# A change to a kernel

A Trainium2 kernel in raw Bass. Each change is traced through the code before it is run; then its result is given, and at the end why.

## The inputs

From the reference program:

~~~python
D_MODEL = 1024
BATCH = 1
SEQ = 1024
DEPTH = 1
DEC_BATCH = 1
DEC_SEQ = 64
PAST_LEN = 512
CHUNK = 64
Q_BLOCK = 128
H_FOX = 8
HD_FOX = 64
D_FOX = H_FOX * HD_FOX
D_CONV = 512
CONV_WIDTH = 31
CONV_STATE = CONV_WIDTH - 1
H_MEM = 4
HD_MEM = 128
D_MEM = H_MEM * HD_MEM
N_MEM = 256
N_BRANCH = 3
PEER_HEADS = 8
PEER_NKEYS = 128
PEER_N = PEER_NKEYS * PEER_NKEYS
PEER_DK = 256
PEER_TOPK = 16
PEER_TOK_BLOCK = 128
EPS = 1e-6
OFF_Q = 0
OFF_K = OFF_Q + D_FOX
OFF_V = OFF_K + D_FOX
OFF_F = OFF_V + D_FOX
OFF_GLU = OFF_F + H_FOX
OFF_MQ = OFF_GLU + 2 * D_CONV
OFF_G = OFF_MQ + D_MEM
IN_COLS = OFF_G + N_BRANCH * D_MODEL
kernel_name = 'fox_conformer_memory_peer_stream_step'
_drawn_inputs = setup_inputs
def setup_inputs(seed: int = 0) -> dict:
    key = jax.random.key(seed)
    ks = iter(jax.random.split(key, 40))
    def nrm(shape, scale):
        return jax.random.normal(next(ks), shape, jnp.float32) * scale
    def gain(shape):
        return 1.0 + nrm(shape, 0.05)
    L = DEPTH
    return {
        'x_prompt': nrm((BATCH, SEQ, D_MODEL), 1.0),
        'x_sample': nrm((DEC_BATCH, DEC_SEQ, D_MODEL), 1.0),
        'mem_prompt': nrm((BATCH, N_MEM, D_MODEL), 1.0),
        'cache_fox_k': nrm((L, DEC_BATCH, PAST_LEN, H_FOX, HD_FOX), 1.0),
        'cache_fox_v': nrm((L, DEC_BATCH, PAST_LEN, H_FOX, HD_FOX), 1.0),
        'cache_fox_logf': jax.nn.log_sigmoid(2.5 + nrm((L, DEC_BATCH, PAST_LEN, H_FOX), 0.5)),
        'cache_conv': nrm((L, DEC_BATCH, CONV_STATE, D_CONV), 0.5),
        'cache_mem_k': nrm((L, DEC_BATCH, N_MEM, H_MEM, HD_MEM), 1.0),
        'cache_mem_v': nrm((L, DEC_BATCH, N_MEM, H_MEM, HD_MEM), 1.0),
        'norm1_w': gain((L, D_MODEL)),
        'w_in': nrm((L, D_MODEL, IN_COLS), D_MODEL ** -0.5),
        'b_forget': 2.5 + nrm((L, H_FOX), 0.5),
        'fox_q_norm': gain((L, HD_FOX)),
        'fox_k_norm': gain((L, HD_FOX)),
        'w_fox_o': nrm((L, D_FOX, D_MODEL), D_FOX ** -0.5),
        'w_dw': nrm((L, CONV_WIDTH, D_CONV), CONV_WIDTH ** -0.5),
        'b_dw': nrm((L, D_CONV), 0.02),
        'conv_ln_w': gain((L, D_CONV)),
        'conv_ln_b': nrm((L, D_CONV), 0.02),
        'w_conv_o': nrm((L, D_CONV, D_MODEL), D_CONV ** -0.5),
        'mem_norm_w': gain((L, D_MODEL)),
        'w_mem_kv': nrm((L, D_MODEL, 2 * D_MEM), D_MODEL ** -0.5),
        'mem_q_norm': gain((L, HD_MEM)),
        'mem_k_norm': gain((L, HD_MEM)),
        'w_mem_o': nrm((L, D_MEM, D_MODEL), D_MEM ** -0.5),
        'w_out': nrm((L, D_MODEL, D_MODEL), D_MODEL ** -0.5),
        'norm2_w': gain((L, D_MODEL)),
        'peer_w_q': nrm((L, D_MODEL, PEER_HEADS * PEER_DK), D_MODEL ** -0.5),
        'peer_keys1': nrm((L, PEER_HEADS, PEER_NKEYS, PEER_DK // 2), (PEER_DK // 2) ** -0.5),
        'peer_keys2': nrm((L, PEER_HEADS, PEER_NKEYS, PEER_DK // 2), (PEER_DK // 2) ** -0.5),
        'peer_u': nrm((L, PEER_N, D_MODEL), D_MODEL ** -0.5),
        'peer_v': nrm((L, PEER_N, D_MODEL), 0.3),
    }
def setup_inputs(seed=0):
    import zlib
    import numpy as np
    out = dict(_drawn_inputs(seed))
    spreads = {}
    factors = {'cache_fox_logf': 21.532,
     'fox_q_norm': 4.113,
     'b_dw': 2.803,
     'conv_ln_b': 4.258,
     'mem_q_norm': 7.335}
    for name, (base, spread) in spreads.items():
        noise = np.random.default_rng([zlib.crc32(name.encode()), seed]).standard_normal(out[name].shape)
        drawn = base * np.exp(spread * noise) if base else spread * noise
        out[name] = __import__('jax').numpy.asarray(drawn.astype(out[name].dtype))
    for name, factor in factors.items():
        out[name] = (out[name] * factor).astype(out[name].dtype)
    return out
~~~

## The kernel

This version passes the check below. Parts that the changes do not touch are left out, as marked.

~~~python
from contextlib import ExitStack
import concourse.bass as bass
from concourse import mybir
F32 = mybir.dt.float32
F32R = mybir.dt.float32r
U32 = mybir.dt.uint32
BF16 = mybir.dt.bfloat16
ALU = mybir.AluOpType
ACT = mybir.ActivationFunctionType
AX = mybir.AxisListType.X
P = 128
D = 1024
KC = D // P
# ... lines 14 to 23 left out
CT = DC // P
CW = 31
HIST = CW - 1
NH, NK, TOPK = 8, 128, 16
# ... lines 28 to 34 left out
S0 = 1
# ... lines 36 to 40 left out
        self.eng, self.sem, self.n = eng, sem, 0
# ... lines 42 to 65 left out
    def sem(self, name, start=S0):
        sem = self.nc.alloc_semaphore(name=f"{self.tag}_{name}")
# ... lines 68 to 72 left out
        engines = (nc.sync, nc.scalar, nc.gpsimd, nc.vector, nc.tensor)
        for sem in self.started:
# ... lines 75 to 128 left out
        before = groups[:i]
# ... lines 130 to 135 left out
def front(nc, io, scr, c, first_head):
# ... lines 137 to 139 left out
    last = {name: max(g.i for g in groups if g.chunk == name) for name in IN_CHUNKS + ("f",)}
    column = {"q": 0, "k": HF * DF, "v": 2 * HF * DF, "ga": C_GLU, "gb": C_GLU + DC, "mq": C_MQ}
    ROW_RING = 3
    with Phase(nc, "front") as p:
# ... lines 144 to 162 left out
        stage, stage_low = p.sb("turned", [P, 2, CT, P]), p.sb("turned_lower", [P, CT, P])
# ... lines 164 to 202 left out
        CACHED = PAST // P + MEMS
# ... lines 204 to 240 left out
        with nc.Block() as block:
            @block.sync
            def _(sp):
# ... lines 244 to 282 left out
                def store_turned(ti, dst, n, low=None):
                    sp.wait_ge(s_turnk, S0 + ti + 1)
                    done = c.stored if ti >= CACHED + len(norm_groups) - 2 else s_tout[ti % 2]
                    if low is not None:
                        for k in range(2):
                            sp.dma_start(dst[k::2].rearrange("h d t -> d h t"), stage[k * DF:(k + 1) * DF, ti % 2, :, 0:n]).then_inc(s_tout[ti % 2], 16)
# ... lines 289 to 291 left out
                    else:
                        for k in range(2):
                            sp.dma_start(dst[2 * k:2 * k + 2].rearrange("h d t -> d h t"), stage[:, ti % 2, 2 * k:2 * k + 2, 0:n]).then_inc(done, 16)
# ... lines 295 to 540 left out
            def _(act):
# ... lines 542 to 575 left out
                def take(g):
# ... lines 577 to 592 left out
                    elif g.kind == "copy":
# ... lines 594 to 596 left out
                        act.activation(kept[0:g.rows, r % ROW_RING, :], pC[0:g.rows, bank, :], ACT.Copy).then_inc(s_kept, 1)
                    elif g.kind == "ga":
# ... lines 599 to 602 left out
                        act.activation(aT[:, g.j, at:at + n], pC[:, bank, 0:n], ACT.Copy).then_inc(s_kept, 1)
# ... lines 604 to 615 left out
                def upper_w(ci, pieces):
                    act.wait_ge(s_group, S0 + last[IN_CHUNKS[ci - 2]] + 1)
                    for k in pieces:
                        act.wait_ge(s_raw[k], S0 + 16 * (ci + 1))
                        act.activation(wh[ci % 2][:, k, :], raw[:, k, :], ACT.Copy).then_inc(s_wu, 1)
# ... lines 621 to 661 left out
            def _(dve):
# ... lines 663 to 714 left out
                def lower_turned(ti, n, gain=None):
# ... lines 716 to 719 left out
                    if gain is None:
                        dve.tensor_tensor(lower_of(ti)[:, :, 0:n], src, stage[:, ti % 2, :, 0:n], ALU.subtract).then_inc(s_low, 1)
                    else:
                        dve.scalar_tensor_tensor(lower_of(ti)[:, :, 0:n], src, gain, stage[:, ti % 2, :, 0:n], ALU.mult, ALU.subtract).then_inc(s_low, 1)
# ... lines 724 to 885 left out
        self.first, self.last = self.tile in (0, 4, SAMPLE), self.tile in (3, 7, SAMPLE)
# ... lines 887 to 907 left out
        before = units[:u.n]
# ... lines 909 to 944 left out
def attention(nc, io, scr, c, late):
# ... lines 946 to 948 left out
    with Phase(nc, "attn") as p:
# ... lines 950 to 953 left out
        S, T, O = p.banks("scores", 4), p.banks("turned", 2), p.banks("out", 2)
# ... lines 955 to 967 left out
        with nc.Block() as block:
            @block.sync
            def _(sp):
# ... lines 971 to 975 left out
                def load(head):
                    b = head % 2
                    if head >= 2:
                        sp.wait_ge(s_scores, S0 + (NT + 1) * (head - 1))
                    if head == 0:
                        sp.sem_inc(s_in[b], 16 * HEAD_LOADS)
                    elif head < HF:
                        load_head(sp, scr, bufs.heads[b], head, s_in[b])
                    else:
                        h = head - HF
                        if h == 0:
                            sp.wait_ge(c.stored, 16 * LAST_STORES)
                        sp.dma_start(qT[b][:], scr["mqT"][h, :, 0:SEQ + SAM]).then_inc(s_in[b], 16)
                        sp.dma_start(kT[b][:, 0:NMEM], scr["mkT"][0, h]).then_inc(s_in[b], 16)
                        sp.dma_start(kT[b][:, NMEM:2 * NMEM], scr["mkT"][1, h]).then_inc(s_in[b], 16)
                    if head >= 2:
                        sp.wait_ge(s_sums, S0 + 3 * (head - 1))
                    if head < HF:
                        sp.dma_start(v[b][:, 0:NT, 0:DF], v_p[head]).then_inc(s_v[b], 16)
                        sp.dma_start(v[b][:, NT:NT + n_past, 0:DF], v_c[head]).then_inc(s_v[b], 16)
                        sp.dma_start(v[b][0:SAM, NT + n_past, 0:DF], v_s[head]).then_inc(s_v[b], 16)
                    else:
                        sp.dma_start(v[b][:, 0:NMEM // P, :], m_p[h]).then_inc(s_v[b], 16)
                        sp.dma_start(v[b][:, NMEM // P:2 * NMEM // P, :], m_c[h]).then_inc(s_v[b], 16)
# ... lines 1000 to 1018 left out
            def _(pe):
                def scores(u):
# ... lines 1021 to 1070 left out
            def _(act):
# ... lines 1072 to 1081 left out
                def keep(u):
                    act.wait_ge(s_sums, S0 + max(0, u.span - 2))
                    for k, (g, blocks) in enumerate(zip(u.group, u.groups)):
                        keys = blocks[0][1]
                        act.wait_ge(s_turn, S0 + g + 1)
                        act.activation(pT[u.part][0:keys, 4 * k:4 * k + len(blocks), u.col:u.col + u.rows],
                                       T[0:keys, g % 2, :].rearrange("p (k t) -> p k t", t=P)[:, 0:len(blocks), 0:u.rows],
                                       ACT.Copy).then_inc(s_kept, 1)
                def scaled(u):
                    k = u.col_at
                    act.wait_ge(s_inv, S0 + u.n + 1)
                    act.activation(rows_of(u), rows_of(u), ACT.Copy, scale=inv[0:u.rows, k:k + 1]).then_inc(s_scaled, 1)
# ... lines 1094 to 1147 left out
AHEAD_ROWS = 16
# ... lines 1149 to 1155 left out
NE = NT - 1
SHORT = 3
TABLED = range(SHORT + 1, NE + 1)
FIRST_TABLED = TABLED[0]
TILE_STEPS = NH * TOPK
SHORT_START, GATHER_END = TILE_STEPS * SHORT, TILE_STEPS * SHORT + TILE_STEPS // 2
STEPS = GATHER_END + TILE_STEPS * len(TABLED)
HEADS = NH * (NE + 1)
FIRST_KEPT = 4
TABLE_COLS = len(TABLED) * P
HALF_TILES = 2 * len(TABLED)
TABLE_RING, STAGE_BLOCKS = 3, 4
# ... lines 1168 to 1172 left out
HEAD_AT = [R - R % NH + (R + NH // 2) % NH if R // NH == 1 else R for R in range(HEADS)]
# ... lines 1174 to 1180 left out
def tile_of(n):
    return min(n // TILE_STEPS if n < GATHER_END else (n + TILE_STEPS // 2) // TILE_STEPS, NE)
# ... lines 1183 to 1217 left out
FRONT_UNITS, FRONT_STEPS = HEADS - FIRST_KEPT + 1, (AHEAD_ROWS, 150)
AFTER_BLOCK = (2, 68)
TABLE_UNITS, TABLE_STEPS = 2 * NK + 1, (150, 390)
PICK_STEPS = {t: (398, 444) if t == FIRST_TABLED else (tile_start(t - 1) + 4, tile_start(t) - 2) for t in TABLED}
LANE_ROUTES = 11
ROUTE_SPANS = ((3, 28, 16, 16), (4, LANE_ROUTES, 28, 144), (LANE_ROUTES, NH * (FIRST_TABLED + 2), 144, 440)) + tuple(
    (NH * t, NH * (t + 1), tile_start(t - 2) + 12, tile_start(t - 1) - 4) for t in TABLED[2:])
# ... lines 1225 to 1227 left out
        for R in range(first, end):
# ... lines 1229 to 1239 left out
def route_step(R, piece):
    return ROUTED_AT[R][piece]
class Weights:
    def __init__(self, phase, name, source):
# ... lines 1244 to 1251 stand in the diff
class TableBuffers:
    def __init__(self, nc, lent):
        sb = lambda name, shape, dt=F32: lent.sb(f"table_{name}", shape, dt)
        T = len(TABLED)
# ... lines 1256 to 1260 left out
        self.hh = sb("h_T_upper", [P, KC, TABLE_COLS], F32R)
        self.kept = sb("second_scores_kept", [P, NK, KEPT_TOKENS[1]])
        self.keys = sb("keys", [P, T, 2, P], BF16)
        self.row, self.ident = sb("row", [P, NK]), sb("identity", [P, P], BF16)
        self.diag = [sb(f"diag{k}", [P, P]) for k in range(DIAGS)]
        self.less_lane, self.one = sb("less_lane", [P, 1]), sb("one", [P, 1])
# ... lines 1267 to 1275 stand in the diff
            self.hot = [one(f"hot{b}", [P, PICK, P]) for b in range(2)]
            self.apart, self.masked = one("apart", [P, PICK * P], BF16), one("masked", [P, PICK, NK])
            self.first_keys, self.picked = one("first_keys", [P, P]), one("picked", [P, P])
            self.wt, self.gl = one("weights", [P, T, P]), one("gelu", [P, P])
            self.scores = [first_scores, one("second_scores", [P, NK, P // 2])]
class OpeningBuffers:
    def __init__(self, nc, lent):
# ... lines 1283 to 1286 left out
        with Lent(nc, "right") as first:
            one = lambda name, shape: first.sb(f"open_{name}", shape)
            self.convT, self.gates, self.m = one("conv_T", [P, CT, P]), one("gates", [P, GATES]), one("merged", [P, D])
            self.mT, self.gain = one("merged_T", [P, KC, P]), one("gain", [P, D])
# ... lines 1291 to 1295 left out
class Late:
    def __init__(self, nc, io, p, first_head):
# ... lines 1298 to 1345 left out
        self.w_q = [Weights(p, "w_q_low", io["peer_w_q"][0][:, 0:half]), w_q_high]
OPEN_U, OPEN_V, GATED_RING, CONV_RING = 3, 3, 3, 4
LENT_U, LENT_V, LENT_UNTIL = 2, 3, (74, 62)
OPEN_STEPS = TILE_STEPS + AHEAD_ROWS
OPEN_LAG, OPEN_WEIGHTS = 11, 8
PAIRS = (1, 2, 0)
UNITS_OPEN = len(PAIRS) * NT
# ... lines 1353 to 1357 left out
    places, uses, last = [], [0] * (own + lent), {}
# ... lines 1359 to 1362 left out
        last[b] = n
# ... lines 1364 to 1379 left out
def opening(nc, io, scr, c, L, p, banks):
# ... lines 1381 to 1398 left out
    s_mturn, s_mT, s_outp, s_x2, s_sq, s_root, s_inv = (p.sem(n) for n in (
        "merged_turned", "mergedT_kept", "out_projected", "x2_summed", "x2_squares", "x2_root", "x2_scale"))
    s_h2, s_hturn, s_hT, s_place = (p.sem(n) for n in ("h2_normed", "h2_turned", "h2T_kept", "h2_in_psum"))
    s_q, s_qk, s_qt, s_qtk, s_sc = (p.sem(n) for n in ("q", "q_kept", "q_turned", "qT_kept", "side_scores"))
    s_route, s_eb, s_ex, s_done, s_inve, s_gate = (p.sem(n) for n in ("route_step", "exp_bias", "exps", "routed", "exp_scale", "gates"))
    s_u, s_v = p.sems("u_gathered", OPEN_U + LENT_U, start=0), p.sems("v_gathered", OPEN_V + LENT_V, start=0)
    s_dot, s_gelu, s_wt, s_vsum = (p.sem(n) for n in ("dots", "gelu", "weights", "vector_sums"))
    s_ulog, s_sig, s_uprod, s_mult, s_add, s_mst = (p.sem("unit_logits"), p.sem("unit_gates"), p.sem("unit_products"), p.sem("products_gated"),
# ... lines 1407 to 1432 left out
    def sync(sp):
# ... lines 1434 to 1464 left out
        L.w_out.load(sp)
# ... lines 1466 to 1468 left out
        sp.wait_ge(s_q, S0 + 2)
# ... lines 1470 to 1474 left out
        for j in range(9, 12):
            sp.wait_ge(s_q, S0 + 2 * (j - 7))
            load_chunk(j)
        def load_first_merged(sp):
            last = next(u for u in reversed(range(UNITS_OPEN)) if unit(u)[1] == 2)
            sp.wait_ge(s_uprod, S0 + 2 * UNITS_OPEN)
            for g in (2 * last, 2 * last + 1):
                sp.wait_ge(s_mst[g % GATED_RING], S0 + 16 * (g // GATED_RING + 1))
            sp.dma_start(L.h2_next[:], scr["m"][1]).then_inc(L.s_m, 16)
        for u in range(UNITS_OPEN):
            t, rows = unit(u)[1:]
# ... lines 1486 to 1496 stand in the diff
            if u + 1 == NT:
                sp.wait_ge(s_uprod, S0 + 2 * NT)
                for k in range(2, CONV_RING):
                    load_conv(NT + k)
            if NT < u + 1 < UNITS_OPEN and u > NT:
                sp.wait_ge(s_add, S0 + 2 * (u - NT))
            if NT <= u + 1 < UNITS_OPEN:
# ... lines 1504 to 1507 left out
            if u + 1 == UNITS_OPEN:
                load_first_merged(sp)
            for h in range(2):
# ... lines 1511 to 1517 left out
                if u + 1 == UNITS_OPEN:
                    sp.dma_start(scr["m"][t - 1, rows:P, cols], O.gated[ring][0:rows, :]).then_inc(s_mst[ring], 16)
        for g in range(2 * UNITS_OPEN - GATED_RING, 2 * UNITS_OPEN):
            extra = sum(k % GATED_RING == g % GATED_RING for k in range(2 * UNITS_OPEN - 2, 2 * UNITS_OPEN))
            sp.wait_ge(s_mst[g % GATED_RING], S0 + 16 * (g // GATED_RING + 1 + extra))
        sp.wait_ge(s_vsum, S0 + TILE_STEPS)
        sp.dma_start(io["y_prompt"][0, 0:P, :], x2[:]).then_inc(s_yout, 16)
    def gpsimd(pool):
        pool.iota(places[:], pattern=[[1 << KEY_BITS, TOPK]], base=0, channel_multiplier=0).then_inc(s_places, 1)
        rows_of = lambda n: idx[:, n // TOPK % HEADS_AHEAD, n % TOPK:n % TOPK + 1]
        def value_row(m):
            b, uses, last = V_PLACES[m]
            if last is not None:
                pool.wait_ge(s_vsum, S0 + last + 1)
            pool.indirect_dma_start(O.v[b][:], None, io["peer_v"][0],
                                    bass.IndirectOffsetOnAxis(ap=rows_of(m), axis=0)).then_inc(s_v[b], 16)
        for n in range(OPEN_STEPS):
# ... lines 1535 to 1546 left out
        def tail(n):
            if n <= OPEN_STEPS + OPEN_LAG:
                value_row(n - OPEN_LAG - 1)
        return tail
    def tensor(pe, ahead):
# ... lines 1552 to 1582 left out
        def turn(src, wait, done):
# ... lines 1584 to 1586 left out
            ins.then_inc(done, 1)
        def query(R):
# ... lines 1589 to 1594 left out
            ins.then_inc(s_q, 1)
# ... lines 1596 to 1608 left out
        def unit_logits(u, h):
# ... lines 1610 to 1620 left out
            ins.then_inc(s_ulog, 1)
# ... lines 1622 to 1674 left out
        ins.then_inc(s_outp, 1)
        turn(x2, (s_x2, S0 + 1), s_hturn)
        pe.wait_ge(s_hT, S0 + 1)
# ... lines 1678 to 1682 left out
        for R in range(1, NH - 1):
# ... lines 1684 to 1722 left out
    def scalar(act, ahead):
        def keep_query(R):
            act.wait_ge(s_q, S0 + R + 1)
# ... lines 1726 to 1728 left out
            act.activation(qs[:], pQ[:, 0, 0:2 * NK], ACT.Copy, scale=L.inv[:, 0:1]).then_inc(s_qk, 1)
        def keep_turned(R):
            act.wait_ge(s_qt, S0 + R + 1)
            act.wait_ge(s_sc, S0 + R)
            act.activation(qT[:], pSums[:, 0, 0:2 * P].rearrange("p (s t) -> p s t", s=2), ACT.Copy).then_inc(s_qtk, 1)
# ... lines 1734 to 1737 left out
        def keep_scores(R):
            act.wait_ge(s_sc, S0 + R + 1)
            act.activation(side_scores(R), scored(R).rearrange("p (s k) -> p s k", s=2), ACT.Copy).then_inc(s_sck, 1)
        def unit_gates(u, h):
            rows, g = unit(u)[2], 2 * u + h
            act.wait_ge(s_ulog, S0 + g + 1)
# ... lines 1744 to 1767 left out
        for h in range(NH):
            act.wait_ge(s_kturn, S0 + h + 1)
            act.activation(keysT[:, 2 * h:2 * h + 2, :], pH[:, h % 2, 0:2 * P].rearrange("p (s k) -> p s k", s=2), ACT.Copy).then_inc(s_kkeep, 1)
# ... lines 1771 to 1782 left out
        act.activation(O.mT[:], pH[:].rearrange("p a (k t) -> p (a k) t", t=P), ACT.Copy).then_inc(s_mT, 1)
# ... lines 1784 to 1787 left out
        for R in range(NH):
# ... lines 1789 to 1794 left out
        for R in (5, 6, 7, 3):
# ... lines 1796 to 1815 left out
        def out_again(k):
            if k == 0:
                act.wait_ge(s_dot, S0 + LENT_UNTIL[0])
                act.wait_ge(s_vsum, S0 + LENT_UNTIL[1])
            act.dma_start(L.w_out.buf[:, k, :], L.w_out.source[k * P:(k + 1) * P, :]).then_inc(L.w_out.ready, 16)
        def queries_in(k):
            if k == 0:
                act.wait_ge(s_uprod, S0 + 4 * NT)
            else:
                act.wait_ge(L.e.s_q, S0 + 2)
# ... lines 1826 to 1854 left out
    def vector(dve, ahead):
# ... lines 1856 to 1859 left out
        def route(R, piece):
# ... lines 1861 to 1914 left out
            elif piece == 15:
                s.wait()
                if R >= HEADS_AHEAD:
                    dve.wait_ge(s_vsum, S0 + TOPK * (R - HEADS_AHEAD + 1))
# ... lines 1919 to 1949 left out
        def vector_sum(m):
# ... lines 1951 to 1953 left out
            dve.wait_ge(s_vsum, S0 + m)
            if m == TILE_STEPS:
                dve.wait_ge(L.e.s_x2, S0 + 1)
            dve.scalar_tensor_tensor(rows_summed(m)[:], O.v[b][:], wt[:, m % COLS:m % COLS + 1], rows_summed(m)[:], ALU.mult, ALU.add).then_inc(s_vsum, 1)
# ... lines 1958 to 1994 left out
        dve.wait_ge(s_outp, S0 + 1)
        dve.tensor_tensor(x2[:], pH[:].rearrange("p a n -> p (a n)"), x2[:], ALU.add).then_inc(s_x2, 1)
        dve.wait_ge(s_hturn, S0 + 1)
        dve.tensor_tensor(h2T[:], pH[:].rearrange("p a (k t) -> p (a k) t", t=P),
                          c.vec[:, V_NORM2:V_NORM2 + KC].unsqueeze(2).broadcast_to([P, KC, P]), ALU.mult).then_inc(s_hT, 1)
# ... lines 2000 to 2008 left out
        for R in range(2):
# ... lines 2010 to 2052 left out
    done = Names()
    done.s_wq, done.s_sig, done.s_mult, done.s_uprod, done.s_add, done.s_vsum, done.s_dot, done.s_yout = s_wq, s_sig, s_mult, s_uprod, s_add, s_vsum, s_dot, s_yout
    done.gated, done.query_columns = [O.gated[(4 * NT + h) % GATED_RING] for h in range(2)], query_columns
    done.spent = [(s, S0 + 16 * 8) for b in range(2) for s in s_chunk[b]] + [(s, S0 + 16) for s in (s_xT0, s_yin, s_gain, s_x)]
    done.spent += [(s, S0 + NH) for s in (s_kturn, s_kkeep, s_q, s_qk, s_qt, s_qtk, s_sc)] + [(s, S0 + 6) for s in (s_glog, s_gkept, s_prod, s_used)]
    done.spent += [(s, S0 + 1) for s in (s_merged, s_mturn, s_mT, s_outp, s_x2, s_sq, s_root, s_inv, s_h2, s_hturn, s_hT)]
    done.sync, done.gpsimd, done.tensor, done.scalar, done.vector = sync, gpsimd, tensor, scalar, vector
# ... lines 2060 to 2062 left out
        self.sem, self.start = sem, start
def experts(nc, io, scr, c, L, p, banks, done):
    h2, h2T, x2, mT, gain, keysT, h2_next, x2_new = L.h2, L.h2T, L.x2, L.mT, L.gain, L.keysT, L.h2_next, L.tile_sum
    ss, root, inv, twins, B = L.ss, L.root, L.inv, L.twins, L.table
# ... lines 2067 to 2076 left out
    s_dot, s_sum, s_diag, s_vsum = p.sem("dots"), p.sem("sums"), p.sem("diagonals"), p.sem("vector_sums")
    s_gelu, s_wt = p.sem("gelu"), p.sem("weights")
    s_h2, s_hturn, s_hT, s_place = (p.sem(n) for n in ("h2_normed", "h2_turned", "h2T_kept", "h2_in_psum"))
    s_m, s_x, s_gain = L.s_m, L.s_x, L.s_gain
    s_mturn, s_mT, s_outp = p.sem("merged_turned"), p.sem("mergedT_kept"), p.sem("out_projected")
    s_sq, s_root, s_inv = p.sem("x2_squares"), p.sem("x2_root"), p.sem("x2_scale")
    s_x2, s_y, s_yout = (p.sem(n) for n in ("x2_summed", "y_rows", "y_stored"))
    s_q, s_qk, s_qt, s_qtk, s_sc = (p.sem(n) for n in ("q", "q_kept", "q_turned", "qT_kept", "side_scores"))
    s_route, s_eb, s_ex, s_done, s_inve, s_gate = (p.sem(n) for n in ("route_step", "exp_bias", "exps", "routed", "exp_scale", "gates"))
    s_twins, s_tidx, s_tg = p.sem("twins"), p.sem("twin_idx"), p.sem("twin_gates")
    spent = iter(done.spent)
    after = lambda: Spent(*next(spent))
    s_xnew, s_x2out, s_h2out, s_hTout, s_h2in, s_hin = (after() for _ in range(6))
    s_x2in, s_scout, s_side, s_sout, s_sin = ([after(), after()] for _ in range(5))
    s_uin = [after() for _ in range(TABLE_RING)]
    s_sck, s_const, s_pconst, s_hh, s_hl = (after() for _ in range(5))
# ... lines 2093 to 2096 left out
    chain_banks = lambda t: pH if t else pQS
    y_p = io["y_prompt"][0].rearrange("(t p) d -> t p d", p=P)[1:]
    twin_idx, twin_g = B.twin_idx, B.twin_g
    def kept_scores(at):
        return L.first_kept[:, :, at] if at < KEPT_TOKENS[0] else B.kept[:, :, at - KEPT_TOKENS[0]]
# ... lines 2102 to 2104 left out
    def banks_of(t):
        return pRows if t in TABLED[::2] else acc
# ... lines 2107 to 2116 left out
    def weight_of(m):
        t = tile_of(m)
        k = m - tile_start(t)
        return B.wt[:, t - FIRST_TABLED, k:k + 1] if t in TABLED else wt[:, m % COLS:m % COLS + 1]
    def groups(G):
        return DOTS[GROUP * G] // GROUP
    def weighted(eng, m):
        t = tile_of(m)
        if t in TABLED:
# ... lines 2126 to 2144 left out
    def sync(sp):
        def load_merged(t):
            sp.wait_ge(s_hturn, S0 + t)
            sp.wait_ge(s_h2out.sem, s_h2out.start + 16 * min(t - 1, SHORT))
            sp.dma_start(h2[:], scr["m"][NE if t == SHORT else prompt_tile(t)]).then_inc(s_m, 16)
# ... lines 2150 to 2159 left out
            sp.wait_ge(s_x2, S0 + t + 1)
            sp.dma_start(scr["x2"][t], x2_new[:]).then_inc(s_x2out.sem, 16)
        def store_h2(t):
            sp.wait_ge(s_h2, S0 + t + 1)
            if t <= SHORT:
# ... lines 2165 to 2171 stand in the diff
            if t == 1:
                sp.wait_ge(done.s_yout, S0 + 16)
            else:
                sp.wait_ge(s_yout, S0 + 16 * (t - 1))
# ... lines 2176 to 2183 left out
        def store_y(t):
            if t < SHORT:
                sp.wait_ge(s_vsum, S0 + VECTOR_SUMS[tile_end(t)])
# ... lines 2187 to 2192 left out
        def load_turned(ks):
            for k in ks:
                sp.wait_ge(s_hTout.sem, s_hTout.start + 16 * (k + 1))
                sp.dma_start(B.h[:, :, k * P:(k + 1) * P], scr["hT"][k]).then_inc(s_hin.sem, 16)
        def load_block(b):
            if b >= TABLE_RING:
                sp.wait_ge(s_uturn.sem, s_uturn.start + TURNS * (b - TABLE_RING + 1))
            sp.dma_start(B.u[b % TABLE_RING][:], io["peer_u"][0][b * NK:(b + 1) * NK, :]).then_inc(s_uin[b % TABLE_RING].sem, 16)
        def store_scores(q):
            sp.wait_ge(s_stage.sem, s_stage.start + STAGE_BLOCKS * (q + 1))
            sp.dma_start(scr["scores"].rearrange("a p n t -> p a (n t)")[:, 1:, q * STAGE_BLOCKS * SAM:(q + 1) * STAGE_BLOCKS * SAM],
                         B.stage[q % 2][:].rearrange("p a n t -> p a (n t)")).then_inc(s_sout[q % 2].sem, 16)
        def load_scores(t):
            k = t - FIRST_TABLED
            for h in range(0 if k else 1, 2):
                if k == 0:
                    sp.wait_ge(s_block.sem, s_block.start + NK)
                    for b in range(2):
                        sp.wait_ge(s_sout[b].sem, s_sout[b].start + 16 * (NK // STAGE_BLOCKS // 2))
                elif k > 1 or h:
# ... lines 2213 to 2220 stand in the diff
                store_h2(t + 1)
                store_hT(t + 1)
            if t + 2 <= NE:
                load_merged(t + 2)
                load_x_new(t + 2)
# ... lines 2226 to 2235 stand in the diff
                store_scores((b - STAGE_BLOCKS) // STAGE_BLOCKS)
            if b in AFTER_BLOCK:
                t = AFTER_BLOCK.index(b)
                store_y(t)
                load_x2(t + 2)
                load_h2(t + 2)
        store_scores(NK // STAGE_BLOCKS - 1)
# ... lines 2243 to 2245 left out
        for t in TABLED:
            if t < NE:
                load_scores(t + 1)
            store_y(t - 1)
            if t < NE:
                load_x2(t + 1)
        store_y(NE)
        sp.wait_ge(s_yout, S0 + 16 * (NE + 1))
    def gpsimd(pool, tail):
# ... lines 2255 to 2270 left out
        def v_row(m):
# ... lines 2272 to 2274 left out
            elif before >= AHEAD_ROWS:
                if by_vector(before):
                    pool.wait_ge(s_vsum, S0 + VECTOR_SUMS[before] + 1)
# ... lines 2278 to 2282 left out
        def constants():
            pool.wait_ge(s_q, S0 + HEADS)
            pool.wait_ge(s_outp, S0 + NE + 1)
            pool.iota(B.less_lane[:], pattern=[[0, 1]], base=0, channel_multiplier=-1, allow_small_or_imprecise_dtypes=True).then_inc(s_pconst.sem, 1)
            pool.iota(B.row[:], pattern=[[1, NK]], base=0, channel_multiplier=0, allow_small_or_imprecise_dtypes=True).then_inc(s_pconst.sem, 1)
            pool.memset(B.one[:], 1.0).then_inc(s_pconst.sem, 1)
        m = AHEAD_ROWS
        for n in range(AHEAD_ROWS, STEPS + V_LAG_LAST):
            tail(n + TILE_STEPS)
            if n == AHEAD_ROWS:
                pool.wait_ge(s_q, S0 + 4)
            elif n == AHEAD_ROWS + ROW_SLOTS - U_IN_MEMORY:
                pool.wait_ge(done.s_uprod, S0 + 2 * UNITS_OPEN)
            elif n == TABLE_STEPS[0] + 100:
# ... lines 2297 to 2301 left out
            while m <= n - lag:
                if m == AHEAD_ROWS:
                    pool.wait_ge(done.s_add, S0 + 4 * NT)
                if tile_of(m) in TABLED:
# ... lines 2306 to 2308 left out
    def tensor(pe):
        def turn_merged(t):
            if t:
                pe.wait_ge(s_m, S0 + 16 * t)
                pe.wait_ge(s_hT, S0 + t)
            else:
                pe.wait_ge(done.s_add, S0 + 2 * NT + 2)
            if t == 1:
                pe.wait_ge(done.s_mult, S0 + 2 * UNITS_OPEN)
# ... lines 2318 to 2321 left out
        def project_out(t, i):
            if i == 0:
                if t == 0:
                    pe.wait_ge(L.w_out.ready, S0 + 16 * (L.w_out.pieces + LENT_U + LENT_V))
# ... lines 2326 to 2328 left out
            if i == 2 * KC - 1:
                ins.then_inc(s_outp, 1)
# ... lines 2331 to 2335 left out
        def query(R):
            if R < 4:
                pe.wait_ge(done.s_wq, S0 + 16 * KC * (R // 2 + 1))
                columns = done.query_columns[:, :, R % 2 * 2 * NK:(R % 2 + 1) * 2 * NK]
            else:
                H = HEAD_AT[R]
                if R in HALF_FIRST:
                    L.w_q[H % NH // 4].wait(pe)
                columns = L.w_q[H % NH // 4].buf[:, :, H % 4 * 2 * NK:(H % 4 + 1) * 2 * NK]
            pe.wait_ge(s_hT, S0 + R // NH + 1)
# ... lines 2346 to 2348 left out
            ins.then_inc(s_q, 1)
# ... lines 2350 to 2382 left out
        def turn_block(b, half):
# ... lines 2384 to 2386 left out
            else:
                pe.wait_ge(s_hT, S0 + NE + 1)
# ... lines 2389 to 2396 left out
        def products(b, ks):
            if ks[0] % 4 == 0:
                pe.wait_ge(s_ul.sem, s_ul.start + TURNS * b + ks[0] // 4 + 1)
            if ks[0] == 0:
                if b >= 2:
                    pe.wait_ge(s_stage.sem, s_stage.start + b - 1)
                elif b == 0:
                    pe.wait_ge(s_qtk, S0 + HEADS)
                    pe.wait_ge(s_hl.sem, s_hl.start + 1)
                else:
                    pe.wait_ge(s_sck.sem, s_sck.start + HEADS - FIRST_KEPT)
# ... lines 2408 to 2431 left out
        def turn_keys(t):
# ... lines 2433 to 2439 left out
            pe.matmul(pH[:, 1, 0:P], B.keys[:, i, 0, :], B.ident[:], start=True, stop=True, skip_group_check=True).then_inc(s_spread.sem, 1)
        def spread_keys(t, g):
# ... lines 2442 to 2444 left out
            for q in range(PICK):
                at = PICK * g + q
                ins = pe.matmul(pH[:, g % 2, q * P:(q + 1) * P], B.ident[:, at:at + 1].broadcast_to([P, P]), B.keys[:, i, 1, :],
                                start=True, stop=True, skip_group_check=True)
            ins.then_inc(s_spread.sem, 1)
        def pick_rows(t, g):
            i, h = PICKS * (t - FIRST_TABLED) + g, g // (PICKS // 2)
            if i == 0:
                pe.wait_ge(s_stage.sem, s_stage.start + NK)
                pe.wait_ge(s_sck.sem, s_sck.start + HEADS - FIRST_KEPT)
# ... lines 2455 to 2459 left out
            for q in range(PICK):
                at = (PICK * g + q) % SAM
                read = B.scores[h][:, :, at] if t > FIRST_TABLED or h else kept_scores(at)
                ins = pe.matmul(pQS[:, i % 2, q * P:(q + 1) * P], B.hot[i % 2][:, q, :], read, start=True, stop=True, skip_group_check=True)
            ins.then_inc(s_pick.sem, 1)
        def turn_dots(t):
# ... lines 2466 to 2468 left out
            pe.transpose(pH[:, 0, 0:P], B.picked[:], c.ident[:]).then_inc(s_fold.sem, 1)
        def row_sum(m):
            t, k = tile_of(m), TENSOR_SUMS[m]
            rows = SAM if t == SHORT else P
            if m == first_of(t):
                if t == SHORT:
                    pe.wait_ge(s_qtk, S0 + HEADS)
# ... lines 2476 to 2479 left out
            if m == last_of(SHORT):
                pe.wait_ge(s_vsum, S0 + VECTOR_SUMS[GATHER_END])
# ... lines 2482 to 2491 left out
        done.tensor(pe, ahead)
        pe.wait_ge(done.s_sig, S0 + 2 * UNITS_OPEN)
        front_units, table_units = front(), table()
        for n in range(AHEAD_ROWS, STEPS + TENSOR_LAG):
            for _ in units_at(FRONT_UNITS, FRONT_STEPS, n):
                next(front_units)
            for _ in units_at(TABLE_UNITS, TABLE_STEPS, n):
                next(table_units)
            for t in TABLED:
# ... lines 2501 to 2512 left out
    def scalar(act):
        def keep_merged(t):
            act.wait_ge(s_mturn, S0 + t + 1)
            act.activation(mT[:], chain_banks(t)[:].rearrange("p a (k t) -> p (a k) t", t=P), ACT.Copy).then_inc(s_mT, 1)
# ... lines 2517 to 2520 left out
            act.wait_ge(s_sq, S0 + t + 1)
            act.activation(root[:], ss[:], ACT.Sqrt, scale=1.0 / D, bias=c.eps[:, 0:1]).then_inc(s_root, 1)
        def keep_h2(t):
            act.wait_ge(s_hturn, S0 + t + 1)
# ... lines 2525 to 2530 stand in the diff
            act.wait_ge(s_qt, S0 + R)
            act.activation(qs[:], query_bank(R)[:, 0:2 * NK], ACT.Copy).then_inc(s_qk, 1)
        def keep_turned(R):
            act.wait_ge(s_qt, S0 + R + 1)
            act.wait_ge(s_sc, S0 + R)
            act.activation(qT[:], query_bank(R)[:, 2 * P:4 * P].rearrange("p (s t) -> p s t", s=2), ACT.Copy).then_inc(s_qtk, 1)
        def keep_scores(R):
# ... lines 2538 to 2541 left out
            act.activation(L.side_stage[i % 2][:], pS[:, 0, 0:2 * NK].rearrange("p (s k) -> p s k", s=2), ACT.Copy).then_inc(s_sck.sem, 1)
# ... lines 2543 to 2546 left out
        def load_side(R):
            i, at = R - FIRST_KEPT, HEAD_AT.index(R) - FIRST_KEPT
            act.wait_ge(s_scout[at % 2].sem, s_scout[at % 2].start + 16 * (at // 2 + 1))
            if i == 0:
                act.wait_ge(done.s_add, S0 + 4 * NT)
# ... lines 2552 to 2558 left out
        def front():
            for t in range(NE + 1):
                for h in range(NH - FIRST_KEPT if t == 0 else NH):
# ... lines 2562 to 2566 left out
                        keep_scores(R - 1)
                    if t < NE and h == (0 if t == 0 else 1):
                        keep_merged(t + 1)
                    if t < NE and h == (3 if t == 0 else 6):
                        square(t + 1)
# ... lines 2572 to 2582 stand in the diff
                act.wait_ge(s_block.sem, s_block.start + b - 1)
            if b == 0 and half == 0:
                act.wait_ge(s_hl.sem, s_hl.start + 1)
            act.activation(B.uh[b % 2][:, 4 * half:4 * half + 4, :], pH[:, half, :].rearrange("p (k i) -> p k i", i=P), ACT.Copy).then_inc(s_uh.sem, 1)
        def lower(b, half):
            act.wait_ge(s_less.sem, s_less.start + TURNS * b + half + 1)
            act.activation(B.ul[b % 2][:, 4 * half:4 * half + 4, :], pH[:, half, :].rearrange("p (k i) -> p k i", i=P), ACT.Copy).then_inc(s_ul.sem, 1)
        def stage_scores(b):
            q = b // STAGE_BLOCKS
            act.wait_ge(s_block.sem, s_block.start + b + 1)
            if q >= 2:
# ... lines 2594 to 2600 stand in the diff
        def table():
            act.wait_ge(s_q, S0 + HEADS)
# ... lines 2603 to 2610 stand in the diff
            yield
            for b in range(NK):
                if b + 1 < NK:
                    upper(b + 1, 0)
                yield
                if b + 1 < NK:
                    lower(b + 1, 0)
                    upper(b + 1, 1)
                    lower(b + 1, 1)
                stage_scores(b)
                yield
        def keep_keys(t):
            i = t - FIRST_TABLED
            act.wait_ge(s_spread.sem, s_spread.start + SPREADS * i + 1)
            act.wait_ge(s_fpick.sem, s_fpick.start + PICKS * i)
            act.activation(B.first_keys[:], pH[:, 1, 0:P], ACT.Copy).then_inc(s_skept.sem, 1)
        def hot_rows(t, g):
            i = t - FIRST_TABLED
            if g == 0 and i == 0:
                act.wait_ge(s_pconst.sem, s_pconst.start + 3)
            act.wait_ge(s_spread.sem, s_spread.start + SPREADS * i + g + 2)
            act.wait_ge(s_hot.sem, s_hot.start + PICKS * i + g)
            act.activation(B.apart[:], pH[:, g % 2, :], ACT.Abs, bias=B.less_lane[:, 0:1]).then_inc(s_skept.sem, 1)
# ... lines 2634 to 2636 left out
            act.activation(B.hot[g % 2][:].rearrange("p q j -> p (q j)"), B.apart[:], ACT.Relu, scale=-1.0, bias=B.one[:, 0:1]).then_inc(s_hot.sem, 1)
        def gelu_table(t):
# ... lines 2639 to 2641 left out
            act.activation(B.gl[:], pH[:, 0, 0:P], ACT.Gelu).then_inc(s_tgelu.sem, 1)
        def diagonal(m):
# ... lines 2644 to 2648 left out
            act.activation(diag[k % DIAGS][:, 0:rows], twins[:] if rows == SAM else c.ident[:], ACT.Copy, scale=weight_of(m)).then_inc(s_diag, 1)
# ... lines 2650 to 2655 left out
        units_of = done.scalar(act, ahead)
        act.wait_ge(s_twins, S0 + 1)
        front_units, table_units = front(), table()
        for n in range(AHEAD_ROWS, STEPS + DIAG_LAG):
# ... lines 2660 to 2662 left out
            for R in range(FIRST_KEPT, HEADS):
# ... lines 2664 to 2667 left out
            for _ in units_at(TABLE_UNITS, TABLE_STEPS, n):
                next(table_units)
            for t in TABLED:
# ... lines 2671 to 2683 left out
    def vector(dve):
# ... lines 2685 to 2688 left out
        def route(R, piece):
# ... lines 2690 to 2745 left out
            elif piece == 15:
                s.wait()
                if R < HEADS_AHEAD:
                    dve.wait_ge(done.s_vsum, S0 + TOPK * (R + HEADS_AHEAD + 1))
                elif R // NH == SHORT:
                    dve.wait_ge(s_vsum, S0 + VECTOR_SUMS[TOPK * HEADS_AHEAD])
                    if R == NH * SHORT:
                        dve.wait_ge(s_q, S0 + HEADS)
                        dve.wait_ge(s_outp, S0 + NE + 1)
                    if R - NH * SHORT >= HEADS_AHEAD:
                        dve.wait_ge(s_tidx, S0 + 2 * (R - NH * SHORT - HEADS_AHEAD + 1))
                elif kept(R) >= HEADS_AHEAD + HEADS_KEPT:
                    before = kept(R) - HEADS_KEPT
                    end = head_end(before if before < NH * SHORT else before + NH)
                    dve.wait_ge(s_vsum, S0 + VECTOR_SUMS[end])
# ... lines 2761 to 2769 left out
        def halves(dst, src, done):
            half = TOPK // 2
            dve.tensor_copy(dst[0:SAM], src[0:SAM, 0:half]).then_inc(done, 1)
            dve.tensor_copy(dst[SAM:P], src[SAM:P, half:]).then_inc(done, 1)
# ... lines 2774 to 2783 left out
        def residual(t):
# ... lines 2785 to 2788 left out
            dve.wait_ge(s_outp, S0 + t + 1)
            rows = x2_new if t else summed(t)
            dve.tensor_tensor(rows[:], chain_banks(t)[:].rearrange("p a n -> p (a n)"), rows[:], ALU.add).then_inc(s_x2, 1)
# ... lines 2792 to 2800 left out
        def place(t):
# ... lines 2802 to 2804 left out
            else:
                dve.wait_ge(s_h2, S0 + 1)
                dve.wait_ge(done.s_dot, S0 + TILE_STEPS)
            dve.tensor_copy(h2_rows, (h2_next if t else h2)[:]).then_inc(s_place, 1)
            dve.wait_ge(s_place, S0 + t + 1)
        def total(t):
            rows = SAM if t == SHORT else P
            dve.wait_ge(s_sum, S0 + TENSOR_SUMS[tile_end(t)])
            dve.wait_ge(s_vsum, S0 + VECTOR_SUMS[tile_end(t)])
# ... lines 2814 to 2821 left out
        def vector_sum(m):
# ... lines 2823 to 2839 left out
            dve.wait_ge(s_vsum, S0 + k)
            if k == 0:
                dve.wait_ge(done.s_vsum, S0 + OPEN_STEPS)
            if t in TABLED:
                half = banks_of(t)[:, 0, :]
                if m == tile_start(t):
                    dve.tensor_scalar(half, slot[:, 0:BANK], weight_of(m), None, ALU.mult).then_inc(s_vsum, 1)
                else:
                    dve.scalar_tensor_tensor(half, slot[:, 0:BANK], weight_of(m), half, ALU.mult, ALU.add).then_inc(s_vsum, 1)
            elif m == SHORT_START:
                dve.wait_ge(s_x2out.sem, s_x2out.start + 16 * NE)
                dve.wait_ge(s_h2, S0 + NE + 1)
                dve.tensor_scalar(rows[:], slot[:], weight_of(m), None, ALU.mult).then_inc(s_vsum, 1)
            else:
                dve.scalar_tensor_tensor(rows[:], slot[:], weight_of(m), rows[:], ALU.mult, ALU.add).then_inc(s_vsum, 1)
# ... lines 2855 to 2865 left out
        def front():
            for t in range(NE + 1):
                for h in range(NH - FIRST_KEPT if t == 0 else NH):
                    if t < NE and h == (2 if t == 0 else 5):
                        residual(t + 1)
                    elif t < NE and h == (3 if t == 0 else 6):
# ... lines 2872 to 2874 left out
        def lower_h():
            dve.wait_ge(s_hh.sem, s_hh.start + 1)
            dve.tensor_tensor(B.hl[:], B.h[:], B.hh[:].bitcast(F32), ALU.subtract).then_inc(s_hl.sem, 1)
        def picked(t, g):
# ... lines 2879 to 2886 left out
            for q in range(PICK):
                at = PICK * g + q
                ins = dve.scalar_tensor_tensor(B.masked[:, q, :], B.row[:], B.first_keys[:, at:at + 1], pQS[:, i % 2, q * P:(q + 1) * P],
                                               ALU.is_equal, ALU.mult, accum_out=B.picked[:, at:at + 1])
            ins.then_inc(s_fpick.sem, 1)
        def table_weights(t):
# ... lines 2893 to 2895 left out
            dve.tensor_tensor(B.wt[:, t - FIRST_TABLED, :], B.gl[:], L.g_kept[:, a:a + NH, :].rearrange("p h j -> p (h j)"), ALU.mult).then_inc(s_twt.sem, 1)
        ahead = Names()
        ahead.residual, ahead.normed, ahead.place, ahead.route, ahead.gate = residual, normed, place, route, gate
        tail = done.vector(dve, ahead)
        front_units = front()
        for n in range(AHEAD_ROWS, STEPS + VECTOR_LAG):
# ... lines 2902 to 2907 left out
                tail(n + TILE_STEPS)
            if n % GROUP == 1 and AHEAD_ROWS + WEIGHT_LAG <= n and dotted(n - WEIGHT_LAG):
                weights((n - WEIGHT_LAG) // GROUP)
            m = n - VECTOR_LAG
            if m >= AHEAD_ROWS and by_vector(m):
# ... lines 2913 to 2919 stand in the diff
            if n == AHEAD_ROWS + 1:
                gate(2)
            for R, piece in ROUTES_AT.get(n - EXP_LAG, ()):
                if piece == TOPK - 1:
                    gate(R)
            for k in TABLED:
# ... lines 2926 to 2930 left out
            for t in range(SHORT, NE):
                if n == tile_end(t) + TENSOR_LAG + 3:
                    total(t)
        total(NE)
    now = Names()
    now.s_q, now.s_mturn, now.s_done, now.s_gate, now.s_x2 = s_q, s_mturn, s_done, s_gate, s_x2
# ... lines 2937 to 2943 left out
    L.e = experts(nc, io, scr, c, L, p, banks, first)
# ... lines 2945 to 2971 left out
def build(nc, io):
    scr = {name: nc.dram_tensor(f"scr_{name}", shape, F32).ap() for name, shape in (
        ("qT", (HF, 2 * DF + DECAY_ROWS, TOK)), ("kT", (HF, 2 * DF + DECAY_ROWS, PAST + TOK)),
        ("mqT", (HM, DM, TOK)), ("mkT", (2, HM, DM, NMEM)), ("xT", (NT + 1, P, KC, P)),
        ("y", (CT, P, CONV_OUT)), ("m", (NT + 1, P, D)), ("x2", (NE + 1, P, D)), ("h2", (NE + 1, P, D)),
        ("hT", (len(TABLED), P, KC, P)), ("side", (HEADS, P, 2, NK)), ("scores", (HALF_TILES, P, NK, SAM)))}
# ... lines 2978 to 3011 left out
~~~

## The check

Each version is built for the chip and then run in the instruction-level simulator with its race detector on. The run must end, and the outputs must be finite and agree with the reference within bounds. A version can fail by a data race, a semaphore race, a deadlock, NaN or inf, wrong values, a read of memory that it has not written, or a refusal by the build. The simulator fills memory that was never written with NaN and refuses most reads of bytes that still belong to an earlier tile. The race detector takes semaphore waits and drains, with what follows from them, as order. Queue order serves between TensorE's matmuls and transposes, except in the row-tile case below; on another engine it does not order a compute instruction's write after an earlier compute instruction's read, whatever the distance. It also counts as data races, when nothing orders them, two engines on one PSUM bank and 32-partition quadrant, reads included; two matmuls from different row tiles of one tiling mode into one bank and quadrant; and two Pool instructions in which different Q7 cores both read or both write the same 16 partitions, the cores being counted from each operand's start partition. A wait on an engine's compute instruction covers its earlier compute instructions. Most reads of SBUF or PSUM bytes last written under another tensor's name are refused, padding included.

## Change 1, to the kernel above

~~~diff
--- before.py
+++ after.py
@@ -1244,8 +1244,8 @@
         self.source, self.pieces = source, source.shape[0] // P
         self.buf = phase.sb(name, [P, self.pieces, source.shape[1]])
         self.ready = phase.sem(f"{name}_in_sbuf")
-    def load(self, sp):
-        for k in range(self.pieces):
+    def load(self, sp, some=None):
+        for k in some or range(self.pieces):
             sp.dma_start(self.buf[:, k, :], self.source[k * P:(k + 1) * P, :]).then_inc(self.ready, 16)
     def wait(self, eng):
         eng.wait_ge(self.ready, S0 + 16 * self.pieces)
@@ -1267,9 +1267,9 @@
         self.twin_idx, self.twin_g = sb("twin_idx", [P, NH, TOPK // 2], U32), sb("twin_gate", [P, NH, TOPK // 2])
         with Lent(nc, "right") as products:
             one = lambda name, shape, dt=F32: products.sb(f"table_{name}", shape, dt)
+            self.stage = [one(f"scores{b}", [P, HALF_TILES - 1, STAGE_BLOCKS, P // 2]) for b in range(2)]
             self.hl = one("h_T_lower", [P, KC, TABLE_COLS], F32R)
             self.u = [one(f"u_block{b}", [P, D]) for b in range(TABLE_RING)]
-            self.stage = [one(f"scores{b}", [P, HALF_TILES - 1, STAGE_BLOCKS, P // 2]) for b in range(2)]
             self.minus = one("minus_identity", [P, P], F32R)
         with Lent(nc, "right") as read:
             one = lambda name, shape, dt=F32: read.sb(f"table_{name}", shape, dt)
@@ -1486,11 +1486,14 @@
             if u == 2:
                 sp.wait_ge(s_done, S0 + 3)
                 load_conv(NT + 1)
+            if u + 1 == UNITS_OPEN:
+                sp.wait_ge(s_ulog, S0 + 2 * u + 1)
+                L.w_q[1].load(sp, range(KC // 2, KC))
             sp.wait_ge(s_ulog, S0 + 2 * u + 2)
             if u + 2 < UNITS_OPEN:
                 load_xT(u + 2)
             if u + 1 == UNITS_OPEN:
-                L.w_q[1].load(sp)
+                L.w_q[1].load(sp, range(0, KC // 2))
             if u == 2 * NT:
                 sp.dma_start(L.gain[:], io["norm2_w"][0].partition_broadcast(P)).then_inc(L.s_gain, 16)
                 sp.dma_start(L.x2[1][:], io["x_prompt"][0, P:2 * P, :]).then_inc(L.s_x[0], 16)
@@ -2165,7 +2168,7 @@
                 sp.dma_start(scr["h2"][t], h2[:]).then_inc(s_h2out.sem, 16)
         def store_hT(t):
             sp.wait_ge(s_hT, S0 + t + 1)
-            if t in TABLED:
+            if t in TABLED[:-1]:
                 sp.dma_start(scr["hT"][t - FIRST_TABLED], h2T[:]).then_inc(s_hTout.sem, 16)
         def load_x2(t):
             sp.wait_ge(s_x2out.sem, s_x2out.start + 16 * t)
@@ -2213,8 +2216,6 @@
                     sp.wait_ge(s_pick.sem, s_pick.start + PICKS * (k - 1) + PICKS // 2 * (h + 1))
                 sp.dma_start(B.scores[h][:], scr["scores"][2 * k + h]).then_inc(s_sin[h].sem, 16)
         load_x_new(1)
-        sp.wait_ge(done.s_vsum, S0 + OPEN_STEPS)
-        L.w_q[0].load(sp)
         for t in range(NE + 1):
             if t < NE:
                 store_x2(t + 1)
@@ -2226,10 +2227,12 @@
             if t == 0:
                 load_x2(1)
                 load_h2(1)
-            if t == NE - 1:
+                sp.wait_ge(done.s_vsum, S0 + OPEN_STEPS)
+                L.w_q[0].load(sp)
+            if t == NE - 2:
                 sp.wait_ge(s_outp, S0 + NE + 1)
-                load_turned(range(len(TABLED)))
-        sp.wait_ge(s_q, S0 + HEADS)
+                load_turned(range(len(TABLED) - 1))
+        sp.wait_ge(s_q, S0 + HEADS - NH // 2)
         for b in range(NK):
             load_block(b)
             if b >= STAGE_BLOCKS and (b - STAGE_BLOCKS) % STAGE_BLOCKS == STAGE_BLOCKS - 1:
@@ -2525,6 +2528,9 @@
             act.wait_ge(s_q, S0 + NH * t)
             if t > FIRST_TABLED:
                 act.wait_ge(s_hTout.sem, s_hTout.start + 16 * (t - FIRST_TABLED))
+            if t == NE:
+                act.wait_ge(s_outp, S0 + NE + 1)
+                act.activation(B.h[:, :, (len(TABLED) - 1) * P:], chain_banks(t)[:].rearrange("p a (k t) -> p (a k) t", t=P), ACT.Copy)
             act.activation(h2T[:], chain_banks(t)[:].rearrange("p a (k t) -> p (a k) t", t=P), ACT.Copy).then_inc(s_hT, 1)
         def keep_query(R):
             act.wait_ge(s_q, S0 + R + 1)
@@ -2572,11 +2578,17 @@
                     keep_turned(R)
                     if t < NE and R == NH * (t + 1) - 1:
                         keep_h2(t + 1)
+                    if R == HEADS - 3:
+                        upper_h()
                     yield
             store_side(HEADS - 2)
             keep_scores(HEADS - 1)
             store_side(HEADS - 1)
             yield
+        def upper_h():
+            act.wait_ge(s_hin.sem, s_hin.start + 16 * (len(TABLED) - 1))
+            act.wait_ge(s_hT, S0 + NE + 1)
+            act.activation(B.hh[:], B.h[:], ACT.Copy).then_inc(s_hh.sem, 1)
         def upper(b, half):
             act.wait_ge(s_uturn.sem, s_uturn.start + TURNS * b + half + 1)
             if b >= 2:
@@ -2594,7 +2606,7 @@
                 act.wait_ge(s_sout[q % 2].sem, s_sout[q % 2].start + 16 * (q // 2))
             if b == 0:
                 act.wait_ge(s_sc, S0 + HEADS)
-                act.wait_ge(s_hTout.sem, s_hTout.start + 16 * len(TABLED))
+                act.wait_ge(s_hTout.sem, s_hTout.start + 16 * (len(TABLED) - 1))
             act.activation(L.first_kept[:, b, :], pQS[:, b % 2, 0:KEPT_TOKENS[0]], ACT.Copy)
             act.activation(B.kept[:, b, :], pQS[:, b % 2, KEPT_TOKENS[0]:SAM], ACT.Copy)
             act.activation(B.stage[q % 2][:, :, b % STAGE_BLOCKS, :], pQS[:, b % 2, SAM:TABLE_COLS].rearrange("p (a t) -> p a t", t=SAM), ACT.Copy).then_inc(s_stage.sem, 1)
@@ -2603,8 +2615,6 @@
             act.wait_ge(s_outp, S0 + NE + 1)
             act.activation(B.minus[:], c.ident[:], ACT.Copy, scale=-1.0).then_inc(s_const.sem, 1)
             act.activation(B.ident[:], c.ident[:], ACT.Copy).then_inc(s_const.sem, 1)
-            act.wait_ge(s_hin.sem, s_hin.start + 16 * len(TABLED))
-            act.activation(B.hh[:], B.h[:], ACT.Copy).then_inc(s_hh.sem, 1)
             for half in range(TURNS):
                 upper(0, half)
                 lower(0, half)
@@ -2913,7 +2923,7 @@
                 vector_sum(m)
             for _ in units_at(FRONT_UNITS, FRONT_STEPS, n - 2):
                 next(front_units)
-            if n == TABLE_STEPS[0] + 1:
+            if n == TABLE_STEPS[0] - 5:
                 lower_h()
             for R, piece in ROUTES_AT.get(n, ()):
                 route(R, piece)
~~~

### Trace

1. The hunks, in order.
- `Weights.load` gains `some`, a list of pieces.
- `TableBuffers`: `stage` moves ahead of `hl` and `u` in the "right" loan, which shifts addresses only.
- Opening `sync`: `w_q[1]` loads pieces 4..7 after `s_ulog` S0+2u+1 and pieces 0..3 after S0+2u+2.
- `store_hT`: the last tabled tile is no longer stored.
- `w_q[0].load` moves from before the t loop to the end of t == 0.
- `load_turned` moves to t == NE-2 with three pieces, and the wait before the blocks drops to HEADS-4.
- `keep_h2(NE)` writes the last columns of `B.h` directly.
- `upper_h` runs at R == HEADS-3 and leaves `table()`.
- `stage_scores` waits for 3*16 on `s_hTout`.
- `lower_h` runs at step 145.

2. Constants. NT = 8, so NE = 7. TABLED is 4..7 and TABLE_COLS is 512. HEADS = 64 and FIRST_TABLED = 4. `TABLE_STEPS[0]` is 150.

3. `load`. `some or range(self.pieces)`: `range(4, 8)` and `range(0, 4)` are both non-empty and therefore true, so each loads 4 pieces. Together `ready` rises by 128, and `wait` asks S0+128. All eight DMAs share the semaphore, but only the full sum is awaited. The Trainium skill's DMA page warns about partial counts on a shared semaphore; none is used here.

4. May pieces 4..7 land while the last unit's second half still reads something? For u = UNITS_OPEN-1, S0+2u+1 means that half h=0 of the last unit is complete. `ins.then_inc(s_ulog, 1)` sits on the last matmul, so the increment marks completion. Only h=1 remains unread. Whether bytes of pieces 4..7 belong to the h=0 columns depends on where `w_q_high` lies, and lines 1298 to 1344 are left out. Pieces 0..3 keep the old wait. The printed lines show no overlap, and this stays the main residual doubt.

5. The "right" loan. `hl` is 8*512*4 = 16 KiB, `u` is 3*4 = 12 KiB, `stage` is 2*7*4*64*4 = 14 KiB and `minus` 0.5 KiB. The total is unchanged, so no space question arises. Which bytes may be written early? `u` follows SP's wait on `s_q` HEADS-4, and `hl` follows `s_hh`. `stage` and `minus` still follow `act.wait_ge(s_q, S0 + HEADS)` in `table()`. So early writers are exactly `hl` and `u`, and the reorder separates them from `stage`.

6. Is `w_q[0]` dead at HEADS-4? HEAD_AT permutes only R//NH == 1, so for tile 7 H = R: heads 56..59 give H % NH // 4 = 0, and 60..63 give 1. `s_q` at S0+60 means heads 0..59 complete, and no later query reads `w_q[0]`. Heads 60..63 read `w_q[1]`. The placement of `hl` and `u` against `w_q[1]` is in unseen lines; no printed line puts them on it.

7. `w_q[0]` later: deadlock? Queries 0..3 use `done.query_columns`, and 4..7 use `w_q[1]`. For R = 8..11 HEAD_AT gives 12..15, again `w_q[1]`. R = 12 is the first to need `w_q[0]`. At t = 0 SP waits on `s_x2` S0+2, `s_hT` S0+2, `s_hturn` S0+2, then `done.s_yout`. The first three are met by `residual(1)` at h=2 and by `turn_h2(1)` and `keep_h2(1)` at R = 7, all before tile 1's queries; `done.s_yout` comes from the opening's `y_prompt` store, which SP issued earlier. The `load_h2(1)` body is left out, but it already preceded t = 1's stores. `done.s_vsum` OPEN_STEPS is still awaited before the load, so the region-free condition is kept.

8. `load_turned` at t = 5. The same pass has run `store_hT(6)`, the third stored tile (4, 5, 6), so `s_hTout` can reach 16*3 for k = 2. Before it comes `sp.wait_ge(s_outp, S0 + NE + 1)`. Does `project_out(7)` need SP work behind that wait? It needs `s_m` of tile 7, issued by `load_merged(t + 2)` at t = 5, just ahead. `turn_merged(7)` waits `s_hT` S0+7, given by `keep_h2(6)`, which asks `s_hTout` 32, given by `store_hT(5)`. No cycle.

9. `store_hT` with `TABLED[:-1]` = 4, 5, 6. `keep_h2(7)` waits 16*3: met. `stage_scores(0)` waits 16*3: met. Nobody loads `scr["hT"][3]` now. `s_hin` gets 48, and `upper_h` waits 16*3.

10. The direct write in `keep_h2(7)`. `B.h[:, :, 384:]` is [128, 8, 128], and the source is PSUM rearranged to the same shape: legal for ScalarE. The DMA pieces cover columns 0..383, so they are disjoint. The region guard `s_outp` S0+8 is waited on just before, the same guard the loads use. The activation has no increment; the next one increments `s_hT`, and a wait on an engine's compute instruction covers its earlier compute instructions. `upper_h` waits `s_hT` S0+8, which closes the same-engine read-after-write.

11. `upper_h` at R = 61. All columns of `B.h` are written: 0..383 by `s_hin`, 384..511 by `s_hT`. The `hh` write formerly followed `s_q` HEADS as well as `s_outp`. Now `s_outp` holds, and `keep_query(61)` has seen `s_q` S0+62. Does `hh` lie on bytes that heads 62 and 63 read? `h` and `hh` come to 32 KiB, the size of `w_out` (8 pieces of 1024 fp32), which `s_outp` frees; `h` was already loaded on `s_outp` alone. The lines before `hh` are left out, so this is consistent rather than proved. The float32r rounding activation itself is unchanged.

12. `lower_h` at 145. DVE waits `s_hh`. ScalarE reaches R = 61 as unit 57 of 61 over steps 16 to 150, about step 143 or 144. At 145 DVE has finished its routes up to step 144, and `lower_h` stands before the routes of step 145. ScalarE's earlier work can need DVE up to its own step and, of DVE's front units, which run two steps late (`n - 2`), those up to t = 6, all done by then, so the wait can be met. The front's last DVE duty, `residual(7)`, lies in t = 6. DVE's reads of `B.h` are ordered through `s_hh`, which follows `s_hin` and `s_hT`. The write to `hl` follows `s_q` S0+62, past all reads of `w_q[0]`.

13. Consumers. `upper(0, 0)` still waits `s_hl`, and `products(0)` waits `s_hl` too. `load_block(0..2)` needs no `uturn`; block 3 waits for it, and PE's block turns wait `s_hT` S0+8. `store_y(0)` after block 2 keeps its `s_vsum` wait.

14. Weighing. Counts, semaphore totals and data coverage all agree, and no cycle appears. The riskiest new accesses are the early half of `w_q[1]` and the early `hl` and `u`. The first rests on `sp.wait_ge(s_ulog, S0 + 2 * u + 1)`, the others on `sp.wait_ge(s_q, S0 + HEADS - NH // 2)` and `s_hh`, subject to unseen placement. A fault there would be a data race. The forecast is a pass.

Verdict before the run: it passes the check (chance of passing: 72 in 100).

### Result

The version failed with a data race.

~~~text
RaceCondition: Single-core race (core 0)
WRITE(table_first_keys) without proper synchronization with prior op READ(table_scores1) that updates open_weight_columns1_in_sbuf5 to 385, but this WRITE only waited on open_weight_columns1_in_sbuf5 >= 369 since its last clear or decrement (166 increments before that are not counted). The prior op is SDMA packets on HWDGE queue of SP (qSPDynamicHW) engines 0,1,2,3,4,5,6,7,8,9,10,11,12,13,14,15 (#792 on engine 0).
Prior Instruction I-8934 :  SP DMACopy wait:S[open_branch_product]>=135 out=[dt.float32@scr_scores_set+1056512:[[8192, 128], [1048576, 7], [1, 256]]] in=[dt.float32@table_scores1_set:[[1792, 128], [256, 7], [1, 256]]] queue=qSPDynamicHW mode=Copy oob_is_err=True cce_op=AluOpType.bypass single_packet=False ant_dge_precooked=True  update:S[open_weight_columns1_in_sbuf5]+=16
Current Instruction I-31009 : ACT Activation wait:S[open_x2_summed]>=2 out=[dt.float32@table_first_keys_set:[[128, 128], [1, 128]]] in=[dt.float32@open_h2_T_ps_set+512:[[1024, 128], [1, 128]], 0, 1, 0] func=ActivationFunctionType.Copy  update:S[open_merged_turned]++1
~~~

## Trying a fix

The message sets ScalarE's write of `first_keys` in `keep_keys` against SP's DMA read of `stage[1]` in `store_scores(31)`. That semaphore, `s_sout[1]`, starts at 129; its sixteenth store brings it to 385. ScalarE waited only for 369, the 16 * 15 of `stage_scores` at q = 31. Moving `stage` to the head of the "right" loan set this off. With `PICK` likely 4, the `read` loan puts `hot`, `apart` and `masked` in its first 7168 bytes, over `stage[0]`, and `first_keys`, `picked`, `wt` and `gl` over `stage[1]`. Only SP waits for both final counts, in `load_scores`. ScalarE must do so before its first write there. `keep_keys` leads the PE and DVE chain, so one place serves all, and the new order of the loan stays.

~~~diff
--- before.py
+++ after.py
@@ -2632,4 +2632,7 @@
         def keep_keys(t):
             i = t - FIRST_TABLED
+            if i == 0:
+                for b in range(2):
+                    act.wait_ge(s_sout[b].sem, s_sout[b].start + 16 * (NK // STAGE_BLOCKS // 2))
             act.wait_ge(s_spread.sem, s_spread.start + SPREADS * i + 1)
             act.wait_ge(s_fpick.sem, s_fpick.start + PICKS * i)
~~~

Both stores' reads complete at start + 256, which is 385 on `s_sout[1]`, before any picking tile is written. `hot` and `apart` follow on ScalarE; DVE's writes likely follow through `s_hot`, `s_pick` and `s_tgelu`. The table units end at step 390 and `keep_keys` comes from about 398, so ScalarE has already given every `s_stage` count that SP needs, and no cycle appears. No space changes. A later fault hidden by this stop is the remaining risk. Chance of passing: 88 in 100.

The patched version passed the check.

The pass confirms that ScalarE lacked the final `s_sout` counts, in the simulator only; the patched version was not run on a chip. The patch cures the fault, and the whole of change 1 stays. It gives up only an overlap of the last stores with the first picks. No other printed place needs the wait. The paths named for DVE's writes rest on left-out lines, as the forecast's "likely" says. No hunk was tested alone.

## Why change 1 failed

A compute engine may write what a DMA reads only once it is ordered after that read; a wait for the DMA's full semaphore count, or one that follows from it, gives that order, and the count of an earlier store on that semaphore does not. The Trainium skill's DMA page makes the completion semaphore the order available, so a chip could store overwritten scores (not run).

Before the move, `stage` lay at 28672 to 43008 bytes of the loan, behind `hl` and `u` and inside `second_scores` (10752 to 43520). The first writer there, `load_scores`, waits for all of `s_sout`.

The trace in hindsight. Step 5 went wrong. It held that no space question arises because the total is unchanged, and then looked only at early writers inside the `products` loan. It never visited the next line in the same hunk, `with Lent(nc, "right") as read:`, whose buffers later take the same bytes. Step 1 had already reduced the hunk to "shifts addresses only", without asking what the new addresses lie under.

The printed code gave the answer. `B.apart[:]` is filled from a whole bank of 512 columns, so `PICK` is 4, and the sizes of `hot`, `apart` and `masked` sum to exactly one stage buffer. The last wait in `stage_scores` stops one store short of the end. `keep_keys` waits on `s_spread` and `s_fpick`, neither of which follows that last store at i = 0, as the message shows.

Step 14 said that a fault would be a data race but placed it at the early half of `w_q[1]` or the early `hl` and `u`. The patched version keeps those accesses and passes, so they were not the fault. Step 12 has a harmless slip: `residual(7)`, at h = 5, is not the front's last DVE duty, since the printed `elif` gives `front()` another at h = 6. That one is still in t = 6, so the step's conclusion holds.

To carry over. When buffers are reordered inside a lent region, lay out the next loan over the same bytes too, and check that the first new write on each byte is ordered after the last use of that byte in the old loan; where an engine overwrites what a DMA store reads, a wait for the store's full semaphore count, or one that follows from it, gives that order.
